# A change to a kernel

A Trainium2 kernel in raw Bass. Each change is traced through the code before it is run; then its result is given, and at the end why.

## The inputs

From the reference program:

~~~python
D_MODEL = 1024
BATCH = 1
SEQ = 256
DEPTH = 2
GRID_W = 64
CTX_LEN = 256
N_EVEN = (DEPTH + 1) // 2
N_ODD = DEPTH // 2
RMS_EPS = 1e-6
POOL_WIDTH = D_MODEL // 2
POOL_WINDOWS = (2, 4, 8, 16)
POOL_GROUP = POOL_WIDTH // len(POOL_WINDOWS)
HG_WIDTH = D_MODEL // 2
HG_HEAD_DIM = 128
HG_HEADS = HG_WIDTH // HG_HEAD_DIM
HG_CHUNK = 64
AB_IN = POOL_WIDTH + 5 * HG_WIDTH
AB_MIX = POOL_WIDTH + HG_WIDTH
ATT_HEAD_DIM = 128
ATT_HEADS = D_MODEL // ATT_HEAD_DIM
ATT_KV_HEADS = 2
ATT_GROUP = ATT_HEADS // ATT_KV_HEADS
ATT_IN = (ATT_HEADS + 2 * ATT_KV_HEADS) * ATT_HEAD_DIM
Q_BLOCK = 128
ROPE_THETA = 10000.0
FFN_HIDDEN = ((8 * D_MODEL + 3 * 256 - 1) // (3 * 256)) * 256
F32 = jnp.float32
CHUNK = 64
D_PLE = 256
N_EVEN_2 = (DEPTH + 1) // 2
N_ODD_2 = DEPTH // 2
D_FF = 2816
A_HEADS = 8
A_KV_HEADS = 2
A_GROUP = A_HEADS // A_KV_HEADS
A_HEAD_DIM = 64
A_WIDTH = A_HEADS * A_HEAD_DIM
A_KV_WIDTH = A_KV_HEADS * A_HEAD_DIM
A_WINDOW = 128
B_WIDTH = 512
B_BLOCKS = 8
def setup_inputs(seed=0):
    out = dict(first_inputs(seed))
    for name, value in second_inputs(seed + 1).items():
        if name != "x":
            out[name + "_2"] = value
    return out
def setup_inputs(seed=0):
    import zlib
    import numpy as np
    out = dict(_drawn_inputs(seed))
    spreads = {}
    factors = {'norm_g': 3.676,
     'hg_lower': 8.0,
     'hg_onorm_g': 8.0,
     'att_qnorm_g': 8.0,
     'att_knorm_g': 8.0,
     'ple_bg_2': 8.0,
     'a_sinks_2': 8.0,
     'b_conv_b_2': 4.898,
     'b_ba_2': 64.0,
     'b_bx_2': 45.448,
     'c_norm_g_2': 25.493}
    for name, (base, spread) in spreads.items():
        noise = np.random.default_rng([zlib.crc32(name.encode()), seed]).standard_normal(out[name].shape)
        drawn = base * np.exp(spread * noise) if base else spread * noise
        out[name] = jnp.asarray(drawn.astype(out[name].dtype))
    for name, factor in factors.items():
        out[name] = (out[name] * factor).astype(out[name].dtype)
    return out
~~~

## The kernel

This version passes the check below. Parts that the changes do not touch are left out, as marked.

~~~python
from contextlib import ExitStack
import numpy as np
import concourse.bass as bass
from concourse import mybir
F32 = mybir.dt.float32
F32R = mybir.dt.float32r
U8 = mybir.dt.uint8
ALU = mybir.AluOpType
ACT = mybir.ActivationFunctionType
AX = mybir.AxisListType
P = 128
D = 1024
DT = D // P
T = 256
# ... lines 15 to 24 left out
ALPHA = ALPHA2 ** 0.5
# ... lines 26 to 28 left out
STAGES = [("ada_first", 8), ("mix0_in", 12), ("ada_rest", 40), ("mix0_out", 4), ("ffn0_lat", FF_CHUNKS), ("ffn0_ctx", FF_CHUNKS),
          ("mix1_in", 6), ("mix1_out", 4), ("ffn1_lat", FF_CHUNKS),
          ("ffn2", FF_CHUNKS), ("mix2_in", 7), ("mix2_out", 4), ("ffn3", FF_CHUNKS), ("ple2", 2), ("emb2", 1), ("ple2b", 2),
          ("ffn4", FF_CHUNKS), ("mix3_in", 16), ("mix3_out", 4), ("ffn5", FF_CHUNKS), ("ple3", 2), ("emb3", 1), ("ple3b", 2)]
# ... lines 33 to 58 left out
    def mark(self, name, key=None, by=1):
        self.raised[name] = self.raised.get(name, 0) + by
        self.marks[name, key] = self.raised[name]
        return by
    def at(self, name, key=None):
        return 1 if self.counts is None else self.counts[name, key]
# ... lines 65 to 72 left out
def build(nc, stream, small, xt, consts, masks, extra, out, counts=None, stop=None, dbg=None):
    with ExitStack() as stack:
        sb = lambda name, shape, dt=F32: stack.enter_context(nc.sbuf_tensor(name, shape, dt))
        S = Signals(nc, stack, counts)
# ... lines 77 to 84 left out
        X = sb("X", [P, DT, T2])
# ... lines 86 to 89 left out
        RI = sb("RI", [P, T2])
        SM = sb("SM", [P, SMALL_COLS])
        CO = sb("CO", [P, 4 * P])
# ... lines 93 to 99 left out
        PS = stack.enter_context(nc.psum_tensor("PS", [P, 8, 512], F32))
        IDENT, ONES, ROPE, CAUSAL = (CO[:, i * P:(i + 1) * P] for i in range(4))
# ... lines 102 to 113 left out
        FFN_INDEX = {n: i for i, n in enumerate(k for k, _ in STAGES if k.startswith("ffn"))}
        SPLIT_BASE, chunks = {}, 0
        for name, count in STAGES:
            if name.startswith(("ffn", "ple")) or name in ("mix0_in", "mix2_in", "mix3_in"):
# ... lines 118 to 134 left out
        TURN_OF = {"ple2b": 2, "ple3b": 2, "ffn4": 1, "mix3_in": 1, "ffn1_lat": 2, "ffn2": 2, "mix2_in": 2}
# ... lines 136 to 161 left out
        GROUPS = DT // 2
        pair = lambda q: slice(2 * q, 2 * q + 2)
# ... lines 164 to 177 left out
        batch_of = lambda g: next(b for b, gs in enumerate(ADA_BATCHES) if g in gs)
        ends_batch = lambda g: any(g == gs[-1] for gs in ADA_BATCHES)
        def pe_ada_rows(pe, g):
            b = batch_of(g)
            row = 2 * (g - ADA_BATCHES[b][0])
            if row == 0:
                pe.matmul(PS[:, b, 0:2], ZERO[:, :], ZERO[:, 0:2], start=True, stop=False, skip_group_check=True)
            for c in range(2):
                n = ada_chunk(g) + c
                need_chunk(pe, n)
                for k in range(DT):
                    strip = slice(32 * (k % 4), 32 * (k % 4) + 32)
                    ins = pe.matmul(PS[strip, b, c * T:(c + 1) * T], CS[:, k, 30 - row:62 - row], ring[:, n % SLOTS, k * 256:(k + 1) * 256],
                                    start=False, stop=(ends_batch(g) and k >= 4), skip_group_check=True, tile_position=(0, 32 * (k % 4)))
# ... lines 192 to 217 left out
        def pe_chunks_as_features_come(pe, tag, chunks, banks):
            for i in chunks:
                pe.wait_ge(split_lo, SPLIT_BASE[tag] + i + 1)
            for k in range(DT):
                if k % 2 == 0:
                    pe.wait_ge(S["x_lo"], S.at("x_lo", (tag, k // 2)))
                for i, bank in zip(chunks, banks):
                    for j in range(2):
# ... lines 226 to 228 left out
                        pe.matmul(o, w_hi, X_HI[:, k, :], start=(k == 0 and j == 0), stop=False, skip_group_check=True)
                        pe.matmul(o, w_hi, X_LO[:, k, :], start=False, stop=False, skip_group_check=True)
                        ins = pe.matmul(o, w_lo, X_HI[:, k, :], start=False, stop=(k == DT - 1), skip_group_check=True)
                    if k == DT - 1:
                        ins.then_inc(multiplied, 1)
        def pe_chunk_split_wide(pe, i, bank, stay):
            pe.wait_ge(split_lo, SPLIT_BASE["mix0_in"] + i + 1)
            w_hi, w_lo = W0_HI[i % 3], RING_R[:, (START["mix0_in"] + i) % SLOTS, :]
            for j in range(NCH if stay else 2):
                o = PS[:, bank + j // 2, (j % 2) * 256:(j % 2 + 1) * 256] if stay else PS[:, bank + j, :]
                for k in range(DT):
                    w = slice(k * 256, (k + 1) * 256) if stay else slice(k * 256 + j * P, k * 256 + (j + 1) * P)
                    ts = slice(j * P, (j + 1) * P) if stay else BOTH
                    for n, (a, b) in enumerate(((w_hi, SQ_R), (w_hi, H_R), (w_lo, SQ_R))):
# ... lines 243 to 245 left out
        def pe_mix0_first_chunks(pe):
            base, n0 = SPLIT_BASE["mix0_in"], START["mix0_in"]
            for k in range(DT):
                if k % 2 == 0:
                    pe.wait_ge(S["x_lo"], S.at("x_lo", ("mix0_in", 1, k // 2)))
# ... lines 251 to 264 left out
        def pe_ffn(pe, tag, turn=None, sums=None):
# ... lines 266 to 269 left out
            def gate_up(i, step, steps, r):
                for half in range(2):
# ... lines 272 to 277 left out
                    for j in range(2):
                        bank = (6, 4)[half] + j
                        for k in range(DT):
                            w = slice(k * 256 + j * P, k * 256 + (j + 1) * P)
                            w_hi, w_lo = w_hi_of(tag, i + half)[:, w], RING_R[:, n % SLOTS, w]
                            pe.matmul(PS[:, bank, :], w_hi, X_PARTS[:, :, k * T:(k + 1) * T], start=(k == 0), stop=False, skip_group_check=True)
                            ins = pe.matmul(PS[:, bank, 0:T], w_lo, X_HI[:, k, :], start=False, stop=(k == DT - 1), skip_group_check=True)
                    ins.then_inc(multiplied, 1)
            def down(d, i, last, r):
                n = n0 + i
                need_split(r, i)
                for t in range(2):
                    for h in range(2):
                        o = PS[:, 2 * t + h, :]
                        for f in range(2):
                            w = slice(f * D + h * 512, f * D + (h + 1) * 512)
                            w_hi, w_lo = w_hi_of(tag, i)[:, w], RING_R[:, n % SLOTS, w]
                            ts = slice(t * P, (t + 1) * P)
                            pe.matmul(o, G_HI[:, d, f, ts], w_hi, start=False, stop=False, skip_group_check=True)
                            pe.matmul(o, G_HI[:, d, f, ts], w_lo, start=False, stop=False, skip_group_check=True)
                            ins = pe.matmul(o, G_LO[:, d, f, ts], w_hi, start=False, stop=(last and f == 1), skip_group_check=True)
                        if last and (t, h) != (1, 1):
                            ins.then_inc(S["tokens_done"], S.mark("tokens_done", (tag, t, h)))
# ... lines 301 to 307 stand in the diff
            pe_chunks_as_features_come(pe, tag, (0, 1), (4, 5))
            first = 0
            if sums:
                turn()
                gate_up(2, 1, 0, 0)
                sums()
                open_sums()
                pe.wait_ge(ffn_gated, g0 + 1)
                down(0, 4, False, 0)
                gate_up(5, 2, 0, 0)
                pe.wait_ge(ffn_gated, g0 + 2)
                down(1, 7, False, 0)
                first = 2
            else:
                open_sums()
# ... lines 323 to 344 left out
        def act_rinv(act, order, tag, cols, eps, bank=None):
            bank = norm_bank(cols) if bank is None else bank
            act.wait_ge(S["feature_sums"], S.at("feature_sums", tag))
            act.activation(RI[:, cols], PS[:, bank, 0:T], ACT.Ln, scale=1.0 / D, bias=EPS[:, eps:eps + 1]).then_inc(order.sem, order.step())
            act.wait_ge(order.sem, order.n)
            act.activation(RI[:, cols], RI[:, cols], ACT.Exp, scale=-0.5).then_inc(S["rinv"], S.mark("rinv", tag))
        def act_squares(act, tag, src, cols, after=None):
            for q in range(GROUPS):
                if after:
                    act.wait_ge(S[after[0]], S.at(after[0], (after[1], q)))
                act.activation(SQ[:, pair(q), cols], src[:, pair(q)], ACT.Square).then_inc(S["squares"], S.mark("squares", (tag, q)))
# ... lines 356 to 360 left out
        def act_round_output(act, tag, nxt, cols, gain, shift):
            for q in range(GROUPS):
                act.wait_ge(S["scaled"], S.at("scaled", (tag, q)))
# ... lines 364 to 391 left out
        def act_split_input(act, tag, x, done, after=None):
            act.wait_ge(multiplied, START[tag] - done)
            for q in range(GROUPS):
                if after:
                    act.wait_ge(S[after[0]], S.at(after[0], (after[1], q)))
                act.activation(X_HI[:, pair(q), :], x[:, pair(q), :], ACT.Identity).then_inc(S["x_hi"], S.mark("x_hi", (tag, q)))
        def dve_split_input(dve, tag, x, groups=range(DT // 2)):
            for q in groups:
                dve.wait_ge(S["x_hi"], S.at("x_hi", (tag, q)))
                dve.tensor_tensor(X_LO[:, pair(q), :], x[:, pair(q), :], X_HI[:, pair(q), :],
                                  ALU.subtract).then_inc(S["x_lo"], S.mark("x_lo", (tag, q)))
# ... lines 403 to 480 left out
        def dve_scale_output(dve, order, tag, nxt, src, cols, gain, shift, out, signal):
            dve.wait_ge(S["rinv"], S.at("rinv", tag))
            r = bc(RI[:, cols].unsqueeze(1), [P, 2, T])
            for q in range(GROUPS + 1):
                if q < GROUPS:
                    dve.tensor_tensor(SQ[:, pair(q), cols], src[:, pair(q)], r, ALU.mult).then_inc(S["scaled"], S.mark("scaled", (tag, q)))
                    dve.wait_ge(S["scaled"], S.at("scaled", (tag, q)))
# ... lines 488 to 492 left out
                if nxt and q:
                    dve.wait_ge(S[signal], S.at(signal, (tag, q - 1)))
                    dve.wait_ge(order.sem, order.n - (1 if q < GROUPS else 0))
                    dve_split_input(dve, nxt, out, (q - 1,))
        def dve_modulate(dve, order, tag, s, g, sh, nxt=None):
            c = STREAM[s]
            dve_scale_output(dve, order, tag, nxt, X[:, :, c], c, lambda k: mod_of(g, k, s), lambda k: mod_of(sh, k, s), H[:, :, c], "normed")
# ... lines 500 to 505 left out
        def pe_tokens(pe, tag, key, x, first, t, h, bank, last, ready=()):
            for i in (2 * h, 2 * h + 1):
                n = START[tag] + i
                need_chunk(pe, n)
                for k in range(DT):
                    if k in ready and i == 2 * h:
                        pe.wait_ge(S["mixer_output"], S.at("mixer_output", ready[k]))
                    ins = pe.matmul(PS[:, bank, (i % 2) * 256:(i % 2 + 1) * 256], x[:, k, first + t * P:first + (t + 1) * P],
                                    ring[:, n % SLOTS, k * 256:(k + 1) * 256], start=(i % 2 == 0 and k == 0),
                                    stop=(i % 2 == 1 and k == DT - 1), skip_group_check=True)
# ... lines 516 to 519 left out
        def pe_turn_tokens(pe, tag, tok, banks):
            for t in range(2):
# ... lines 522 to 526 left out
                for k in range(DT):
                    ins = pe.transpose(PS[:, banks[k // 2], (k % 2) * T + t * P:(k % 2) * T + (t + 1) * P], tok[:, t, k * P:(k + 1) * P], IDENT)
# ... lines 529 to 553 left out
        def dve_add_turned(dve, order, tag, banks, g, s, nxt=None):
            c = STREAM[s]
            for q in range(GROUPS + 1):
                if q < GROUPS:
                    dve.wait_ge(S["turned_back"], S.at("turned_back", (tag, q)))
                    for k in (2 * q, 2 * q + 1):
                        ins = dve.scalar_tensor_tensor(out=X[:, k, c], in0=PS[:, banks[q], (k % 2) * T:(k % 2 + 1) * T], scalar=mod_of(g, k, s),
                                                       in1=X[:, k, c], op0=ALU.mult, op1=ALU.add)
# ... lines 562 to 564 left out
                if nxt and q:
                    dve.wait_ge(S["residual"], S.at("residual", (tag, q - 1)))
                    dve.wait_ge(order.sem, order.n - (1 if q < GROUPS else 0))
                    dve_split_input(dve, nxt, X[:, :, c], (q - 1,))
            dve.wait_ge(S["residual"], S.at("residual", (tag, GROUPS - 1)))
# ... lines 570 to 614 left out
        def halves(ap, lv, which):
            return ap.rearrange("p (n two h) -> p n two h", two=2, h=1 << lv)[:, :, which, :]
        def pe_mix0(pe):
# ... lines 618 to 633 left out
            for i, (lv, d) in enumerate(STEPS):
# ... lines 635 to 650 left out
            def keys_turned(d):
                for j in range(3):
# ... lines 653 to 657 left out
                    for h in range(HEADS):
                        ins = pe.transpose(PS[:, KEY_BANKS[j], h * P:(h + 1) * P],
                                           E2[:, d, h * T2 + ORD[d][j] * P:h * T2 + (ORD[d][j] + 1) * P], IDENT)
# ... lines 661 to 686 left out
            for h in range(HEADS):
# ... lines 688 to 691 left out
                for c in range(NCH):
# ... lines 693 to 698 left out
                    for i, (a, b) in enumerate(terms):
# ... lines 700 to 721 left out
        def act_mix0(act, order):
# ... lines 723 to 727 left out
            for q in range(GROUPS):
                if q < 3:
                    act_split_chunk(act, "mix0_in", q)
                for s in (0, 1):
                    act.wait_ge(S["normed"], S.at("normed", (("mix0", s), q)))
                    act.activation(SQ_R[:, pair(q), STREAM[s]], H[:, pair(q), STREAM[s]], ACT.Identity).then_inc(S["x_hi"], S.mark("x_hi", ("mix0_in", s, q)))
# ... lines 734 to 747 left out
            for i, (lv, d) in enumerate(STEPS):
# ... lines 749 to 779 left out
        def dve_mix0(dve, order):
# ... lines 781 to 791 left out
            def keys_and_sums(d):
# ... lines 793 to 795 left out
                for h in range(HEADS):
                    bh = b[:, h * T2:(h + 1) * T2]
                    ins = dve.tensor_tensor_scan(bh, RI[:, :], bh, 0.0, ALU.mult, ALU.add)
# ... lines 799 to 801 left out
            dve.memset(RI[:, :], 1.0).then_inc(order.sem, order.step())
            dve.wait_ge(order.sem, order.n)
            dve.memset(RI.rearrange("p (n c) -> p n c", c=P)[:, :, 0:1], 0.0).then_inc(order.sem, order.step())
# ... lines 805 to 833 left out
            ident4 = bc(IDENT.unsqueeze(1), [P, NCH, P])
# ... lines 835 to 853 left out
            for i, (lv, d) in enumerate(STEPS):
# ... lines 855 to 897 left out
        def pool_mix0(pool, order):
# ... lines 899 to 921 left out
            for i, (lv, d) in enumerate(STEPS):
# ... lines 923 to 954 left out
        def pe_mix1(pe):
            n0 = START["mix1_in"]
            pe.wait_ge(S["normed"], S.at("normed", (("mix1", 0), GROUPS - 1)))
# ... lines 958 to 973 left out
            pe.wait_ge(S["normed"], S.at("normed", (("mix1", 1), GROUPS - 1)))
# ... lines 975 to 991 left out
            def values(i):
# ... lines 993 to 996 left out
                for st in range(NCH):
                    ins = pe.transpose(PS[:, 5 + i % 2, st * P:(st + 1) * P], PR[:, i % PROB_BUFS, st * P:(st + 1) * P], IDENT)
# ... lines 999 to 1024 left out
        def act_mix1(act, order):
# ... lines 1026 to 1032 left out
            act_squares(act, ("mix1", 1), X[:, :, CTX], CTX, ("residual", "ffn0_ctx"))
# ... lines 1034 to 1065 left out
        def dve_mix1(dve, order):
# ... lines 1067 to 1094 left out
            def maxima(i):
                dve.wait_ge(S["scores"], S.at("scores", i))
                dve.tensor_reduce(NEGMAX[:, i:i + 1], PS[:, SCORE_BANKS1[i % PROB_BUFS], :], AX.X, ALU.max).then_inc(order.sem, order.step())
                dve.wait_ge(order.sem, order.n)
                dve.tensor_scalar(NEGMAX[:, i:i + 1], NEGMAX[:, i:i + 1], -QUERY_SCALE, None, ALU.mult).then_inc(S["neg_max"], S.mark("neg_max", i))
            for i in range(AHEAD):
                maxima(i)
            for i in range(UNITS):
                dve.wait_ge(S["probs"], S.at("probs", i))
                dve.reciprocal(RECIP[:, i:i + 1], PSUM_OF[:, i:i + 1]).then_inc(order.sem, order.step())
                dve.wait_ge(order.sem, order.n)
                dve.tensor_scalar(PR[:, i % PROB_BUFS, :], PR[:, i % PROB_BUFS, :], RECIP[:, i:i + 1], None, ALU.mult).then_inc(S["probs_scaled"], S.mark("probs_scaled", i))
                if i + AHEAD < UNITS:
                    maxima(i + AHEAD)
                if i % 4 == 2 and i > 2:
                    take_heads(dve, i // 4 - 1)
            take_heads(dve, 3)
        def take_heads(dve, hp):
            dve.wait_ge(S["head_mixed"], S.at("head_mixed", 2 * hp + 1))
# ... lines 1114 to 1134 stand in the diff
                for k in ks:
                    ins = pe.matmul(PS[:, 2 * t + i // 2, (i % 2) * 256:(i % 2 + 1) * 256], x[:, k, t * P:(t + 1) * P],
                                    ring[:, n % SLOTS, k * 256:(k + 1) * 256], start=False, stop=(i % 2 == 1 and k == DT - 1), skip_group_check=True)
                if ks[-1] == DT - 1 and t == 0 and i % 2:
                    ins.then_inc(S["tokens_done"], S.mark("tokens_done", (tag, t, i // 2)))
                if ks[-1] == DT - 1 and t == 1:
                    ins.then_inc(multiplied, 1)
            if outputs:
                pe.wait_ge(S["mixer_output"], S.at("mixer_output", outputs[0]))
                for i in range(2):
                    need_chunk(pe, START[tag] + i)
                    for t in range(2):
                        products(i, t, range(4))
                pe.wait_ge(S["mixer_output"], S.at("mixer_output", outputs[1]))
            for i in range(4):
# ... lines 1150 to 1152 left out
        def pe_layernorm(pe, tag, tok=TOK):
            for first in (0, 4):
                for t in range(2):
                    pe.wait_ge(S["normed"], S.at("normed", (tag, t if first == 0 else 1)))
                    pe.wait_ge(S["token_high"], S.at("token_high", (tag, t if first == 0 else 1)))
                    for k in range(first, first + 4):
                        ins = pe.transpose(turned_at(k)[:, t * P:(t + 1) * P], tok[:, t, k * P:(k + 1) * P], IDENT)
# ... lines 1160 to 1165 left out
        def act_layernorm(act, order, tag, g, nxt):
# ... lines 1167 to 1179 left out
            for q in range(GROUPS):
                act.wait_ge(S["ln_out"], S.at("ln_out", (tag, q)))
                act.activation(X_HI[:, pair(q), :], XL[:, pair(q)], ACT.Identity).then_inc(S["x_hi"], S.mark("x_hi", (nxt, q)))
# ... lines 1183 to 1186 left out
        def dve_layernorm(dve, order, tag, g, nxt):
# ... lines 1188 to 1223 left out
            for q in range(GROUPS + 1):
                if q < GROUPS:
                    dve.wait_ge(S["turned_back"], S.at("turned_back", (tag, q)))
                    for k in (2 * q, 2 * q + 1):
                        ins = dve.tensor_scalar(XL[:, k], turned_at(k), ln_gain(g)(k), ln_shift(g)(k), ALU.mult, ALU.add)
# ... lines 1229 to 1231 left out
                if q:
                    dve.wait_ge(S["ln_out"], S.at("ln_out", (tag, q - 1)))
                    dve.wait_ge(order.sem, order.n - (1 if q < GROUPS else 0))
                    dve_split_input(dve, nxt, XL, (q - 1,))
# ... lines 1236 to 1256 left out
        def act_ple(act, order, l):
# ... lines 1258 to 1263 left out
            def round_up(q):
                act.wait_ge(S["ple_out"], S.at("ple_out", (l, q)))
                act.activation(X_HI[:, pair(q), :], XL[:, pair(q), :], ACT.Identity).then_inc(S["x_hi"], S.mark("x_hi", ("ffn4", q)))
# ... lines 1267 to 1269 left out
            if l == 2:
                act_split_chunk(act, "ffn4", 0, free=first + 2)
            gates(2)
            if l == 2:
                act_split_chunk(act, "ffn4", 1, free=then + 1)
                act.wait_ge(multiplied, START["ffn4"])
                round_up(0)
            gates(3)
            if l == 2:
                for q in range(1, GROUPS):
                    round_up(q)
                act_split_chunk(act, "ffn4", 2, free=START["ffn4"])
        def dve_ple(dve, order, l):
            emb = PS[:, 4:8, :].rearrange("p b (m t) -> p (b m) t", t=T)
            def add(q):
                dve.wait_ge(S["ple_gate"], S.at("ple_gate", (l, 2 * q + 1)))
                dve.tensor_tensor(SQ[:, pair(q), LAT], SQ[:, pair(q), LAT], emb[:, pair(q)], ALU.mult).then_inc(order.sem, order.step())
                dve.wait_ge(order.sem, order.n)
                dve.tensor_tensor(XL[:, pair(q)], XL[:, pair(q)], SQ[:, pair(q), LAT], ALU.add).then_inc(S["ple_out"], S.mark("ple_out", (l, q)))
# ... lines 1289 to 1292 left out
            if l == 2:
                dve_split_chunk(dve, "ffn4", 0)
            add(2)
            if l == 2:
                dve_split_chunk(dve, "ffn4", 1)
                dve_split_input(dve, "ffn4", XL, (0,))
            add(3)
            if l == 2:
                dve_split_input(dve, "ffn4", XL, (1, 2, 3))
                dve_split_chunk(dve, "ffn4", 2)
            dve.wait_ge(S["ple_out"], S.at("ple_out", (l, GROUPS - 1)))
# ... lines 1304 to 1324 left out
        def pe_mix2(pe):
            n0 = START["mix2_in"]
            for i in range(2):
                pe.wait_ge(split_lo, SPLIT_BASE["mix2_in"] + i + 1)
            for k in range(DT):
                if k % 2 == 0:
                    pe.wait_ge(S["x_lo"], S.at("x_lo", ("mix2_in", k // 2)))
                for i, j, bank in ((0, 0, 0), (1, 0, 1), (1, 1, 1)):
                    w = slice(k * 256 + j * P, k * 256 + (j + 1) * P)
                    w_hi, w_lo = w_hi_of("mix2_in", i)[:, w], RING_R[:, (n0 + i) % SLOTS, w]
                    o = PS[:, bank, j * T:(j + 1) * T]
                    pe.matmul(o, w_hi, X_HI[:, k, :], start=(k == 0 and j == 0), stop=False, skip_group_check=True)
                    pe.matmul(o, w_hi, X_LO[:, k, :], start=False, stop=False, skip_group_check=True)
                    pe.matmul(o, w_lo, X_HI[:, k, :], start=False, stop=(k == DT - 1), skip_group_check=True)
                w = slice(k * 256 + P, (k + 1) * 256)
                w_hi, w_lo = w_hi_of("mix2_in", 0)[:, w], RING_R[:, n0 % SLOTS, w]
                for t in range(2):
                    o, ts = PS[:, 0, T + t * P:T + (t + 1) * P], slice(t * P, (t + 1) * P)
                    pe.matmul(o, X_HI[:, k, ts], w_hi, start=False, stop=False, skip_group_check=True)
                    pe.matmul(o, X_LO[:, k, ts], w_hi, start=False, stop=False, skip_group_check=True)
                    ins = pe.matmul(o, X_HI[:, k, ts], w_lo, start=False, stop=(k == DT - 1), skip_group_check=True)
# ... lines 1346 to 1355 left out
            pe_chunk_split(pe, "mix2_in", 2, 2)
            pe_chunk_split(pe, "mix2_in", 3, 3)
            pe.wait_ge(S["queries_taken"], S.at("queries_taken", 1))
            scores(0)
            pe_chunk_split(pe, "mix2_in", 4, 4)
            scores(1)
            pe_chunk_split(pe, "mix2_in", 5, 5)
# ... lines 1363 to 1370 left out
            pe_chunk_split(pe, "mix2_in", 6, 6)
            for n in range(WH):
                if n % 4 == 0:
                    pe.wait_ge(S["wprobs_scaled"], S.at("wprobs_scaled", n // 4))
                if n == 2:
                    pe.wait_ge(S["gates_sigmoid"], S.at("gates_sigmoid", 1))
                if n >= 4:
                    pe.wait_ge(S["wturned"], S.at("wturned", n - 4))
                for c in range(3):
                    ins = pe.transpose(PS[:, SCORE_BANKS[n % 4], c * P:(c + 1) * P], SC[:, n, c * P:(c + 1) * P], IDENT)
                ins.then_inc(S["wturn"], S.mark("wturn", n))
            for n in range(WH):
                j, g = HEAD_AT[n] % 4, 64 * (HEAD_AT[n] // 4)
                pe.wait_ge(S["wturned"], S.at("wturned", n))
                v = lambda t: KV[:, T + t * P + g:T + t * P + g + 64]
                o = PS[g:g + 64, MIXED_BANKS[n // 4], :]
                c = (j % 2) * T
                pe.matmul(o[:, c:c + P], v(0), PTW[:, n, 0:P], start=True, stop=True)
                pe.matmul(o[:, c + P:c + T], v(0), PTW[:, n, P:2 * P], start=True, stop=False)
# ... lines 1390 to 1396 stand in the diff
            act_split_chunk(act, "mix2_in", 3)
            need_product(act, n0)
            act.activation(KV, PS[:, 0, :], ACT.Identity).then_inc(S["kv_taken"], S.mark("kv_taken"))
            for i in range(2):
                act_split_chunk(act, "mix2_in", 4 + i)
                need_product(act, n0 + 1 + i)
                act.activation(flat(QW[:, 2 * i:2 * i + 2, :]), PS[:, 1 + i, :], ACT.Identity).then_inc(S["queries_taken"], S.mark("queries_taken", i))
            act_ln_exp(act)
            act.wait_ge(S["neg_abs_lam"], S.at("neg_abs_lam"))
            act.activation(SPL[:, 1, :], SPL[:, 1, :], ACT.Exp).then_inc(order.sem, order.step())
            act.wait_ge(order.sem, order.n)
            act.activation(SPL[:, 1, :], SPL[:, 1, :], ACT.Ln, bias=EPS[:, 2:3]).then_inc(S["softplus_tail"], S.mark("softplus_tail"))
            act_split_chunk(act, "mix2_in", 6)
            for half in range(2):
                act.wait_ge(S["sink_less_max"], S.at("sink_less_max", half))
# ... lines 1412 to 1420 left out
            for g, (dst, bias) in enumerate(((GR, "b_ba"), (GI, "b_bx"))):
# ... lines 1422 to 1444 left out
        def dve_mix2(dve, order):
            n0 = START["mix2_in"]
# ... lines 1447 to 1475 left out
            def maxima(half):
# ... lines 1477 to 1480 left out
                for tt in range(2):
                    dve.tensor_reduce(MW[:, ns, tt], blocks(SC)[tt][:, ns, :], AX.X, ALU.max).then_inc(order.sem, order.step())
# ... lines 1483 to 1501 left out
            for i in range(3, 6):
                dve_split_chunk(dve, "mix2_in", i)
# ... lines 1504 to 1507 left out
            dve_split_chunk(dve, "mix2_in", 6)
# ... lines 1509 to 1574 left out
        NEGL = X[:, 0:4, CTX]
        def unit(i):
            return i // 4, slice((i % 4) * P, (i % 4 + 1) * P)
        def pe_mix3(pe):
            n0 = START["mix3_in"]
            pe_chunks_as_features_come(pe, "mix3_in", (0, 1), (0, 1))
            for j in range(2):
                for k in range(DT):
                    ins = pe.matmul(PS[0:DH, 7, j * T:(j + 1) * T], sm("w_ba")[:, k * 16 + j * 8:k * 16 + (j + 1) * 8], X[:, k, LAT],
                                    start=(k == 0), stop=(k == DT - 1))
            ins.then_inc(S["logits"], S.mark("logits"))
            def turn_side(i, src, bank):
                for u in range(4 * (i % 4), 4 * (i % 4) + 4):
                    ins = pe.transpose(PS[:, bank, unit(u)[1]], src[:, u // 2, (u % 2) * P:(u % 2 + 1) * P], IDENT)
                ins.then_inc(S["side_turned"], S.mark("side_turned", i))
            for i in range(2, 12):
                if i >= 6:
                    pe.wait_ge(S["conv3"], S.at("conv3", i - 6))
                pe_chunk_split(pe, "mix3_in", i, i % 6)
                if i == 4:
                    pe.wait_ge(S["rows3"], S.at("rows3"))
                    for c in range(2):
                        for j, src in enumerate((GROW, BROW, W8[0:DH, 0, :])):
                            ins = pe.transpose(PS[:, 7, (3 * c + j) * DH:(3 * c + j + 1) * DH], src[:, c * P:(c + 1) * P], IDENT[0:DH, 0:DH])
# ... lines 1599 to 1604 left out
            def z_chunk(i):
# ... lines 1606 to 1609 left out
                pe_chunk_split(pe, "mix3_in", i, 2 + i % 2)
            def head_sums(us):
                for j, u in enumerate(us):
                    pe.wait_ge(S["delta_squares"], S.at("delta_squares", u))
                    if u < 4:
                        pe.wait_ge(S["head_rinv"], S.at("head_rinv", ("delta", 4 + j)))
# ... lines 1616 to 1621 left out
                    pe.matmul(PS[:, SPREAD_BANKS[j], :], ONES, SQ[:, u, :], start=True, stop=True).then_inc(S["head_sums"], S.mark("head_sums", ("delta", u)))
            def spread(h):
                if h < 4:
                    pe.wait_ge(S["head_rinv"], S.at("head_rinv", ("delta", h)))
                else:
                    pe.wait_ge(S["decay_operands"], S.at("decay_operands", h - 4))
                pe.matmul(PS[:, SPREAD_BANKS[h % 4], :], bc(IDENT[0:DH, h:h + 1], [DH, P]), ROWS[0:DH, :, :], start=True, stop=True).then_inc(S["row_spread"], S.mark("row_spread", h))
# ... lines 1629 to 1657 left out
            def last_z_part(part):
                if part == 0:
                    pe.wait_ge(split_lo, SPLIT_BASE["mix3_in"] + 16)
                    pe.wait_ge(S["side_taken"], S.at("side_taken", 6))
                j = part // 2
                for k in range(4 * (part % 2), 4 * (part % 2) + 4):
                    w = slice(k * 256 + j * P, k * 256 + (j + 1) * P)
                    o, w_hi, w_lo = PS[:, 6, j * T:(j + 1) * T], w_hi_of("mix3_in", 15)[:, w], RING_R[:, (START["mix3_in"] + 15) % SLOTS, w]
# ... lines 1666 to 1671 left out
            for lv in range(INNER):
# ... lines 1673 to 1678 left out
                for g in range(2):
# ... lines 1680 to 1683 left out
                    for h in range(DH):
                        for half in (TOP, LOWER):
                            rhs = XI[half, g * DH + h, :] if lv else IDENT[half, half]
# ... lines 1687 to 1742 left out
                    col = lambda h: slice((h % 4) * P, (h % 4 + 1) * P)
                    pe.wait_ge(S["new_values_taken"], S.at("new_values_taken", (c, q)))
                    if (c, q) == (0, 1):
                        pe.wait_ge(S["inverse"], S.at("inverse", (INNER, 1, "turned")))
                    for h in hs:
                        o = PS[:, 4 + h // 2, (h % 2) * T + c * P:(h % 2) * T + (c + 1) * P]
                        v = RV[:, 1, h * P:(h + 1) * P]
                        if c:
                            pe.matmul(o, ST3[:, h * P:(h + 1) * P], QG[:, h, P:T], start=True, stop=False)
                        ins = pe.matmul(o, v, AT[:, h, c * P:(c + 1) * P], start=not c, stop=True)
                    if c == 0:
                        for h in hs:
                            ins = pe.matmul(PS[:, q, col(h)], KDEC[:, 2 * h, :], RV[:, 1, h * P:(h + 1) * P], start=True, stop=True)
                        ins.then_inc(S["state_product"], S.mark("state_product", q))
            ins.then_inc(S["delta_mixed"], S.mark("delta_mixed"))
# ... lines 1758 to 1764 stand in the diff
            act_split_chunk(act, "mix3_in", 3)
            act.wait_ge(S["logits"], S.at("logits"))
            act.activation(BROW, PS[0:DH, 7, 0:T], ACT.Sigmoid).then_inc(S["beta3"], S.mark("beta3"))
            act.activation(W8[0:DH, 1, :], PS[0:DH, 7, T:T2], ACT.Identity, bias=sm("dt_bias")[0:DH, :]).then_inc(order.sem, order.step())
            act_ln_exp(act)
            act.wait_ge(order.sem, order.n)
            act.activation(W8[0:DH, 2, :], W8[0:DH, 1, :], ACT.Abs).then_inc(order.sem, order.step())
            act.wait_ge(order.sem, order.n)
            act.activation(W8[0:DH, 2, :], W8[0:DH, 2, :], ACT.Exp, scale=-1.0).then_inc(order.sem, order.step())
            act.wait_ge(order.sem, order.n)
            act.activation(W8[0:DH, 2, :], W8[0:DH, 2, :], ACT.Ln, bias=EPS[0:DH, 2:3]).then_inc(order.sem, order.step())
            act.wait_ge(order.sem, order.n)
            act.activation(NA[:, 0:1], sm("a_log")[0:DH, :], ACT.Exp).then_inc(S["decay_rate"], S.mark("decay_rate"))
            def newest_tap(i):
                need_product(act, START["mix3_in"] + i)
# ... lines 1780 to 1795 left out
            for i in range(1, 13):
                if i < 12:
                    act_split_chunk(act, "mix3_in", i + 3)
# ... lines 1799 to 1810 left out
            for us in ((4, 5, 6, 7), (0, 1, 2, 3)):
                for j, u in enumerate(us):
                    act.wait_ge(S["head_sums"], S.at("head_sums", ("delta", u)))
                    act.activation(RN3[:, u, :], PS[:, SPREAD_BANKS[j], :], ACT.Ln, bias=EPS[:, 0:1]).then_inc(order.sem, order.step())
                act.wait_ge(order.sem, order.n)
                for u in us:
                    act.activation(RN3[:, u, :], RN3[:, u, :], ACT.Exp, scale=-0.5).then_inc(S["head_rinv"], S.mark("head_rinv", ("delta", u)))
# ... lines 1818 to 1821 left out
            for h in range(DH):
# ... lines 1823 to 1836 left out
                if h == 1:
                    act_split_chunk(act, "mix3_in", 15)
# ... lines 1839 to 1865 left out
                        zs = flat(ZS[:, 2 * u:2 * u + 2, :])
                        act.activation(zs, zs, ACT.Silu).then_inc(S["z_taken"], S.mark("z_taken", ("silu", u)))
            act_ln_exp(act)
            act.wait_ge(S["delta_mixed"], S.at("delta_mixed"))
            for u in range(4):
                act.activation(SQ[:, u, :], PS[:, 4 + u, :], ACT.Square).then_inc(S["o_squares"], S.mark("o_squares", ("delta", u)))
            for u in range(4):
                act.wait_ge(S["o_sums"], S.at("o_sums", ("delta", u)))
                act.activation(SQ[:, 4 + u, :], PS[:, u, :], ACT.Ln, scale=1.0 / P, bias=EPS[:, 0:1]).then_inc(order.sem, order.step())
                act.wait_ge(order.sem, order.n)
                act.activation(SQ[:, 4 + u, :], SQ[:, 4 + u, :], ACT.Exp, scale=-0.5).then_inc(S["o_rinv"], S.mark("o_rinv", ("delta", u)))
        def pool_mix3(pool):
            pool.wait_ge(S["ln_out"], S.at("ln_out", ("ffn4", GROUPS - 1)))
            pool.wait_ge(S["x_hi"], S.at("x_hi", ("mix3_in", GROUPS - 1)))
            for u in (4, 5, 6, 7, 0, 1, 2, 3):
# ... lines 1881 to 1886 stand in the diff
            n0 = START["mix3_in"]
            def decay_rows():
                dve.wait_ge(S["decay_rate"], S.at("decay_rate"))
                dve.tensor_scalar(NA[:, 1:2], NA[:, 0:1], -1.0, None, ALU.mult).then_inc(order.sem, order.step())
                dve.wait_ge(order.sem, order.n)
                dve.scalar_tensor_tensor(out=W8[0:DH, 3, :], in0=W8[0:DH, 1, :], scalar=0.0, in1=W8[0:DH, 2, :],
                                                   op0=ALU.max, op1=ALU.add).then_inc(order.sem, order.step())
                dve.wait_ge(order.sem, order.n)
                dve.tensor_scalar(W8[0:DH, 3, :], W8[0:DH, 3, :], NA[:, 1:2], None, ALU.mult).then_inc(order.sem, order.step())
                dve.wait_ge(order.sem, order.n)
                dve.memset(W8[0:DH, 1, :], 1.0).then_inc(order.sem, order.step())
                dve.wait_ge(order.sem, order.n)
                for c in range(2):
                    cs = slice(c * P, (c + 1) * P)
                    dve.tensor_tensor_scan(GROW[:, cs], W8[0:DH, 1, cs], W8[0:DH, 3, cs], 0.0, ALU.mult, ALU.add).then_inc(order.sem, order.step())
# ... lines 1902 to 1905 left out
            for i in range(12):
                dve_split_chunk(dve, "mix3_in", i + 3)
# ... lines 1908 to 1923 left out
                if i == 1:
                    for half in (TOP, LOWER):
                        dve.tensor_copy(DIAG[half], IDENT[half, half]).then_inc(order.sem, order.step())
# ... lines 1927 to 1929 left out
            for u in (4, 5, 6, 7, 0, 1, 2, 3):
                dve.wait_ge(S["head_rinv"], S.at("head_rinv", ("delta", u)))
# ... lines 1932 to 1965 left out
            for h in range(1, DH):
                if h == 2:
                    dve_split_chunk(dve, "mix3_in", 15)
# ... lines 1969 to 2027 left out
            for u in range(4):
                dve.wait_ge(S["o_rinv"], S.at("o_rinv", ("delta", u)))
# ... lines 2030 to 2032 left out
                dve.wait_ge(order.sem, order.n)
                dve.wait_ge(S["z_taken"], S.at("z_taken", ("silu", u)))
                ins = dve.tensor_tensor(o, o, ZS[:, 2 * u:2 * u + 2, :], ALU.mult)
                if u % 2:
                    ins.then_inc(S["mixer_output"], S.mark("mixer_output", 3 if u == 3 else "first heads"))
                else:
                    ins.then_inc(order.sem, order.step())
        block = stack.enter_context(nc.Block())
        PARTS = ["mix0", "layer0", "mix1", "layer1", "preffn2", "mix2", "layer2", "preffn3", "mix3", "layer3"]
        AFTER = {"mix0": "mix0_out", "layer0": "ffn0_ctx", "mix1": "mix1_out", "layer1": "ffn1_lat", "preffn2": "ffn2",
                 "mix2": "mix2_out", "layer2": "ple2b", "preffn3": "ffn4", "mix3": "mix3_out", "layer3": "ple3b"}
        LASTUSE = START[AFTER[stop or "layer3"]] + dict(STAGES)[AFTER[stop or "layer3"]]
        go = lambda part: stop is None or PARTS.index(part) <= PARTS.index(stop)
        def dve_rest(dve, order):
# ... lines 2047 to 2054 stand in the diff
            dve_rms_tokens(dve, order, "mix1_post", 0, LOW, TOK1[0], need_tokens(dve, "mix1_out", "mix1_post", OUT_LAST))
            dve_add_turned(dve, order, "mix1_post", HIGH, LAYER1 + G_MIXOUT, 0)
            dve_modulate(dve, order, "ffn1_pre", 0, LAYER1 + G_FFN, LAYER1 + SH_FFN, "ffn1_lat")
            dve_split_chunk(dve, "ffn1_lat", 2)
            dve_ffn(dve, "ffn1_lat")
            for i in range(2):
                dve_split_chunk(dve, "ffn2", i)
            dve_rms_tokens(dve, order, "ffn1_lat", 0, LOW, TOK1[0], need_tokens(dve, "ffn1_lat", "ffn1_lat", FFN_LAST))
            dve_add_turned(dve, order, "ffn1_lat", TURN_BANKS, LAYER1 + G_FFNOUT, 0, "ffn2")
            dve_split_chunk(dve, "ffn2", 2)
            for l in (2, 3):
                if not go(f"preffn{l}"):
                    return
                dve_ffn(dve, f"ffn{2 * l - 2}")
                dve_layernorm(dve, order, f"ffn{2 * l - 2}", 3 * (l - 2), f"mix{l}_in")
# ... lines 2070 to 2079 left out
        def _(sp):
            sp.dma_start(SM[:, :], small).then_inc(S["small_loaded"], S.mark("small_loaded", by=16))
            sp.dma_start(CO[:, :], consts).then_inc(S["consts_loaded"], S.mark("consts_loaded", by=16))
            sp.dma_start(X[:, :, :], xt).then_inc(S["x_loaded"], S.mark("x_loaded", by=16))
# ... lines 2084 to 2091 left out
            if stop:
                sp.wait_ge(S["finished"], S.at("finished"))
                sp.dma_start(out, X[:, :, :]).then_inc(S["stored"], S.mark("stored", by=16))
            else:
                for q in range(GROUPS):
                    sp.wait_ge(S["ple_out"], S.at("ple_out", (3, q)))
                    sp.dma_start(out[:, pair(q), :], XL[:, pair(q), :]).then_inc(S["stored"], S.mark("stored", by=16))
# ... lines 2099 to 2101 left out
        def _(pe):
# ... lines 2103 to 2106 left out
            pe.wait_ge(S["selector"], S.at("selector", 3))
# ... lines 2108 to 2123 left out
            pe_ffn(pe, "ffn2")
            pe_layernorm(pe, "ffn2")
# ... lines 2126 to 2131 left out
            pe_ffn(pe, "ffn3")
            pe_embedding(pe, 2, range(0, 2))
            pe_layernorm(pe, "ffn3")
# ... lines 2135 to 2138 left out
            pe_ffn(pe, "ffn4")
            pe_layernorm(pe, "ffn4")
# ... lines 2141 to 2146 left out
            pe_ffn(pe, "ffn5")
            pe_embedding(pe, 3, range(0, 2))
            pe_layernorm(pe, "ffn5")
# ... lines 2150 to 2152 left out
        def _(act):
# ... lines 2154 to 2161 left out
            for s in (0, 1):
                act_squares(act, ("mix0", s), X[:, :, STREAM[s]], STREAM[s])
# ... lines 2164 to 2171 left out
            act_squares(act, ("ffn0_pre", 0), X[:, :, LAT], LAT, ("residual", ("mix0_post", 0)))
# ... lines 2173 to 2176 left out
            def normalise_before(tag, s, after):
                act_squares(act, tag, X[:, :, STREAM[s]], STREAM[s], ("residual", after))
# ... lines 2179 to 2193 left out
            act_squares(act, "ffn1_pre", XL, LAT, ("residual", "mix1_post"))
# ... lines 2195 to 2198 left out
            for i in range(2):
                act_split_chunk(act, "ffn2", i, free=START["ffn2"] - 2 + i)
            act_rms_tokens(act, order, "ffn1_lat", 0, LOW, TOK1[0])
            act_split_input(act, "ffn2", XL, 0, ("residual", "ffn1_lat"))
            act_split_chunk(act, "ffn2", 2)
# ... lines 2204 to 2218 left out
        def _(dve):
# ... lines 2220 to 2223 left out
            for q in range(4):
                strip = slice(32 * q, 32 * q + 32)
                dve.tensor_copy(SEL[strip, :], IDENT[strip, strip]).then_inc(S["selector"], S.mark("selector", q))
            for i, v in enumerate((RMS_EPS, 4 * LN_EPS, 1.0, LN_EPS)):
# ... lines 2228 to 2241 left out
            for s in (0, 1):
                dve.wait_ge(S["rinv"], S.at("rinv", ("mix0", s)))
                r = bc(RI[:, STREAM[s]].unsqueeze(1), [P, 2, T])
                for q in range(GROUPS):
                    dve.tensor_tensor(SQ[:, pair(q), STREAM[s]], X[:, pair(q), STREAM[s]], r, ALU.mult).then_inc(S["scaled"], S.mark("scaled", (("mix0", s), q)))
# ... lines 2247 to 2249 left out
            dve.wait_ge(S["scaled"], S.at("scaled", (("mix0", 1), GROUPS - 1)))
            for q in range(GROUPS + 1):
                for s in (0, 1) if q < GROUPS else ():
# ... lines 2253 to 2257 left out
                for s in (0, 1) if q else ():
                    dve.wait_ge(S["x_hi"], S.at("x_hi", ("mix0_in", s, q - 1)))
                    dve.wait_ge(S["normed"], S.at("normed", (("mix0", s), q - 1)))
                    dve.wait_ge(order.sem, order.n - (2 if q < GROUPS else 0))
                    at = H_R[:, pair(q - 1), STREAM[s]], H[:, pair(q - 1), STREAM[s]], SQ_R[:, pair(q - 1), STREAM[s]]
                    dve.tensor_tensor(*at, ALU.subtract).then_inc(S["x_lo"], S.mark("x_lo", ("mix0_in", s, q - 1)))
# ... lines 2264 to 2289 left out
            dve.memset(TMP[:, 62:63], 0.0).then_inc(S["finished"], S.mark("finished"))
        @block.gpsimd
        def _(pool):
            order = Order(S["pool_order"])
            pool_mix0(pool, order)
            if not go("mix1"):
                return
            pool.wait_ge(S["residual"], S.at("residual", (("mix0_post", 1), GROUPS - 1)))
            pool.dma_start(AR[:, 7168:7680], extra["rope"]).then_inc(S["rope_loaded"], S.mark("rope_loaded", by=16))
            pemb = PEMB.rearrange("p l k t -> p (l k t)")
            if not go("mix2"):
                return
            pool.wait_ge(S["normed"], S.at("normed", (("mix1", 1), GROUPS - 1)))
            pool.dma_start(NEGL, extra["negl"]).then_inc(S["negm_loaded"], S.mark("negm_loaded", by=16))
# ... lines 2304 to 2318 stand in the diff
    a = a.reshape(*a.shape[:-1], a.shape[-1] // P, P)
    return np.ascontiguousarray(np.moveaxis(a, -1, 0))
def chunks_in(w):
    k, n = w.shape
    return w.reshape(k // P, P, n // 256, 256).transpose(2, 1, 0, 3).reshape(n // 256, P, -1)
def chunks_out(w):
    return w.reshape(w.shape[0] // 256, 2, P, D).transpose(0, 2, 1, 3).reshape(-1, P, 2 * D)
def chunks_ffn(wg, wu, wd):
    g, u, d = chunks_in(wg), chunks_in(wu), chunks_out(wd)
    order = [g[0], u[0]]
    for i in range(1, FF_STEPS):
        order += [g[i], u[i], d[i - 1]]
    return np.stack(order + [d[FF_STEPS - 1]])
def shape_constants():
    eye, ones = np.eye(P, dtype=np.float32), np.ones((P, P), np.float32)
# ... lines 2334 to 2360 left out
    for half, (at, keys) in enumerate(((0, P), (P, T))):
# ... lines 2362 to 2372 left out
def lay_out(inputs):
# ... lines 2374 to 2396 left out
    parts["mix2_in"] = chunks_in(np.concatenate([w[:, 512:768], w[:, :512][:, perm], w[:, 768:]], 1))
    wo = g["ab_w_out_2"][0]
    parts["mix2_out"] = chunks_in(np.concatenate([wo[:512][perm], wo[512:]], 0))
    parts["mix3_in"] = chunks_in(g["c_w_in_2"][0][:, :4096])[[8, 9, 10, 11, 4, 5, 6, 7, 0, 1, 2, 3, 12, 13, 14, 15]]
# ... lines 2401 to 2428 left out
    for i, name in enumerate(("b_wa_2", "b_wx_2")):
# ... lines 2430 to 2451 left out
~~~

## The check

Each version is built for the chip and then run in the instruction-level simulator with its race detector on. The run must end, and the outputs must be finite and agree with the reference within bounds. A version can fail by a data race, a semaphore race, a deadlock, NaN or inf, wrong values, a read of memory that it has not written, or a refusal by the build. The simulator fills memory that was never written with NaN and refuses most reads of bytes that still belong to an earlier tile.

## Change 1, to the kernel above

~~~diff
--- before.py
+++ after.py
@@ -301,7 +301,7 @@
                 ins.then_inc(multiplied, 1)
             def open_sums():
                 if tag in ("ffn2", "ffn3", "ffn4", "ffn5"):
-                    pe_residual_into_tokens(pe, 1)
+                    pe_residual_into_tokens(pe, tag)
                 else:
                     for b in range(4):
                         pe.matmul(PS[:, b, 0:2], ZERO[:, :], ZERO[:, 0:2], start=True, stop=False, skip_group_check=True)
@@ -1114,21 +1114,25 @@
             dve.tensor_copy(CAT1[:, 2 * hp:2 * hp + 2, :].rearrange("p a b -> p (a b)"), PS[:, (7, 0)[hp % 2], :]).then_inc(S["heads_taken"], S.mark("heads_taken", hp))
         ACC = PS[:, 0:4, :].rearrange("p b (m t) -> p (b m) t", t=T)
         XL = X[:, :, LAT]
-        SCALED_IDENT = [RI[:, i * P:(i + 1) * P] for i in range(2)]
         STATS = RI[:, 256:280].rearrange("p (t n) -> p t n", t=2)
         MEANVAR = RI[:, 280:284].rearrange("p (t n) -> p t n", t=2)
         RSTD, NEGMEAN = RI[:, 284:286], RI[:, 286:288]
         TOK = SQ[:, 0:4, :].rearrange("p a b -> p (a b)").rearrange("p (t n) -> p t n", t=2)
         TURN_BANKS = (6, 7, 2, 3)
         turned_at = lambda k: PS[:, TURN_BANKS[k // 2], (k % 2) * T:(k % 2 + 1) * T]
-        def pe_residual_into_tokens(pe, which, sums_read=()):
-            pe.wait_ge(S["selector"], S.at("selector", ("scaled", 1)))
+        def pe_residual_into_tokens(pe, tag, sums_read=()):
             for t in range(2):
                 if sums_read:
                     pe.wait_ge(S["o_rinv"], S.at("o_rinv", sums_read[t]))
                 for k in range(DT):
-                    pe.matmul(PS[:, 2 * t + k // 4, (k % 4) * P:(k % 4 + 1) * P], X[:, k, T + t * P:T + (t + 1) * P], SCALED_IDENT[which],
-                              start=(k % 4 == 0), stop=False, skip_group_check=True)
+                    if t == 0 and k % 2 == 0:
+                        pe.wait_ge(S["x_scaled"], S.at("x_scaled", (tag, k // 2)))
+                    pe.matmul(PS[:, 2 * t + k // 4, (k % 4) * P:(k % 4 + 1) * P], X[:, k, T + t * P:T + (t + 1) * P], IDENT,
+                              start=(k % 4 == 0), stop=False, is_transpose=True, skip_group_check=True)
+        def pool_scale_residual(pool, tag, factor):
+            for q in range(GROUPS):
+                pool.wait_ge(S["x_lo"], S.at("x_lo", (tag, q)))
+                pool.tensor_scalar(XL[:, pair(q), :], XL[:, pair(q), :], factor, None, ALU.mult).then_inc(S["x_scaled"], S.mark("x_scaled", (tag, q)))
         def pe_out_tokens(pe, tag, x, outputs=None):
             def products(i, t, ks):
                 n = START[tag] + i
@@ -1390,7 +1394,7 @@
                 ins = pe.matmul(o[:, c + P:c + T], v(1), PTW[:, n, 2 * P:KEYS], start=False, stop=True)
                 if n % 4 == 3:
                     ins.then_inc(S["wmixed"], S.mark("wmixed", n // 4))
-            pe_residual_into_tokens(pe, 0)
+            pe_residual_into_tokens(pe, "mix2_in")
             pe_out_tokens(pe, "mix2_out", CAT2, ("attention", 2))
         def act_mix2(act, order):
             n0 = START["mix2_in"]
@@ -1758,7 +1762,7 @@
             for u in range(4):
                 pe.wait_ge(S["o_squares"], S.at("o_squares", ("delta", u)))
                 pe.matmul(PS[:, u, :], ONES, SQ[:, u, :], start=True, stop=True).then_inc(S["o_sums"], S.mark("o_sums", ("delta", u)))
-            pe_residual_into_tokens(pe, 0, (("delta", 1), ("delta", 3)))
+            pe_residual_into_tokens(pe, "mix3_in", (("delta", 1), ("delta", 3)))
             pe_out_tokens(pe, "mix3_out", OD, ("first heads", 3))
         def act_mix3(act, order):
             n0 = START["mix3_in"]
@@ -1881,6 +1885,9 @@
                 pool.wait_ge(S["conv_silu"], S.at("conv_silu", u if u >= 4 else 8 + u))
                 x = QKV[:, 2 * u:2 * u + 2, :]
                 pool.tensor_tensor(SQ[:, u, :].rearrange("p (a b) -> p a b", a=2), x, x, ALU.mult).then_inc(S["delta_squares"], S.mark("delta_squares", u))
+            pool.wait_ge(S["logits"], S.at("logits"))
+            pool_scale_residual(pool, "mix3_in", ALPHA)
+            pool.wait_ge(S["x_scaled"], S.at("x_scaled", ("mix3_in", GROUPS - 1)))
             need_product(pool, START["mix3_in"] + 15)
             pool.memset(XTF[LOWER, :, 0:64], 0.0).then_inc(S["zeros"], S.mark("zeros", "corner"))
         def dve_mix3(dve, order):
@@ -2047,8 +2054,6 @@
             if not go("mix1"):
                 return
             dve_modulate(dve, order, ("mix1", 1), 1, LAYER1 + G_MIX, LAYER1 + SH_MIX)
-            for i, c in enumerate((ALPHA, 2 * ALPHA)):
-                dve.tensor_scalar(SCALED_IDENT[i], IDENT, c, None, ALU.mult).then_inc(S["selector"], S.mark("selector", ("scaled", i)))
             dve_mix1(dve, order)
             for i in range(2):
                 dve_split_chunk(dve, "ffn1_lat", i)
@@ -2304,15 +2309,20 @@
             pool.wait_ge(S["residual"], S.at("residual", ("ffn1_lat", GROUPS - 1)))
             pool.dma_start(BIAS.rearrange("p h n -> p (h n)"), extra["bias"]).then_inc(S["bias_loaded"], S.mark("bias_loaded", by=16))
             pool.dma_start(H[:, 0:2, :].rearrange("p a b -> p (a b)"), extra["wax"]).then_inc(S["gates_loaded"], S.mark("gates_loaded", by=16))
+            pool_scale_residual(pool, "ffn2", 2 * ALPHA)
+            pool_scale_residual(pool, "mix2_in", ALPHA)
             pool.wait_ge(S["mixer_output"], S.at("mixer_output", 2))
             pool.dma_start(pemb, extra["pt"]).then_inc(S["emb_loaded"], S.mark("emb_loaded", 2, by=16))
+            pool_scale_residual(pool, "ffn3", 2 * ALPHA)
             if not go("mix3"):
                 return
+            pool_scale_residual(pool, "ffn4", 2 * ALPHA)
             pool_mix3(pool)
             if not go("layer3"):
                 return
             pool.wait_ge(S["delta_mixed"], S.at("delta_mixed"))
             pool.dma_start(pemb, extra["pt"]).then_inc(S["emb_loaded"], S.mark("emb_loaded", 3, by=16))
+            pool_scale_residual(pool, "ffn5", 2 * ALPHA)
         return S.marks
 def tiles(a):
     a = np.asarray(a)
~~~

### Trace

1. Hunks in order.
 - `open_sums`: passes `tag` instead of index 1 for ffn2 to ffn5; PS banks 0 to 3.
 - Helper hunk: removes `SCALED_IDENT` (RI columns 0 to 255) and the wait on `selector` ("scaled", 1). Adds waits on a new semaphore `x_scaled`. The matmuls now take `IDENT` with `is_transpose=True`. `pool_scale_residual` rewrites `XL` in place.
 - `pe_mix2` and `pe_mix3`: pass "mix2_in" and "mix3_in".
 - `pool_mix3`: adds a wait on `logits`, the scaling, and a wait on its own `x_scaled`.
 - `dve_rest`: removes the two writes of `SCALED_IDENT`.
 - GpSimd main program: adds scalings for ffn2, mix2_in, ffn3, ffn4 and ffn5.

2. Factors. The old list was `(ALPHA, 2 * ALPHA)`. Index 1 served the ffn tags and index 0 served mix2 and mix3. The new calls give 2·ALPHA for ffn2, ffn3, ffn4 and ffn5, and ALPHA for mix2_in and mix3_in. All six residual calls have a matching scaling. Each one scales a fresh `XL`, provided `XL` is rewritten between tags: ffn2 works on the `dve_add_turned` result, mix2_in and mix3_in on the layernorm output `XL[:, k]`, ffn4 on the `ple_out` value. The call giving ffn3 and ffn5 their input is left out, but the printed layernorm writes all of `XL` and then splits it under `nxt`. No value is scaled twice.

3. Columns. PE reads `X[:, k, T + t * P:...]`, that is 256 to 383 and 384 to 511. `XL = X[:, :, LAT]`, and the old logits and residual code treats that half as the latent stream. The NEGL load goes to `X[:, 0:4, CTX]`, the other half. `pair(q)` covers k = 2q and 2q+1, and PE waits for q = k // 2 at k = 0, 2, 4, 6 when t is 0. The t = 1 pass reads only groups already waited for.

4. Does Pool overwrite `XL` while the split still reads it? `dve_split_input` reads `x[:, pair(q), :]` and then raises `x_lo` on (tag, q). Before that it waits `x_hi` on (tag, q), raised by the ACT instruction that read the same pair into `X_HI`. Pool waits `x_lo` for that same q, so both readers have completed. For ffn4, `round_up` plays ACT's part, after `ple_out`. The count: four increments per tag, all from DVE in queue order, so no foreign increment can meet the wait.

5. Are there further readers of `XL` after the split? In mix3, `pe_mix3` reads `X[:, k, LAT]` for the logits, with the last matmul raising `logits`. Pool has `pool.wait_ge(S["logits"], ...)` before the scaling, and the Trainium skill states on its TensorE page that matmuls complete in program order, so that one increment covers all sixteen. In mix2 the printed products use `X_HI` and `X_LO`. The PLE add reads `XL` before writing `ple_out`; `x_hi` for ffn4 waits on that, so it precedes the scaling. `act_squares` on `XL` ends with ffn1_pre. The output DMA reads `XL` after `ple_out` of layer 3, later than every scaling.

6. Next writers of `XL`: does layernorm's write race with Pool or with PE's transposes? Layernorm writes after `turned_back`, raised by PE transposes that follow the residual in PE order, and PE itself waited for each `x_scaled`. The chain Pool, PE, DVE is closed for all four groups.

7. Order inside the residual. In ffn2, `pe_chunks_as_features_come` waits every `x_lo` of the tag before `open_sums`. Pool then only needs its own queue to arrive. Before ffn2 its queue holds a wait on `residual` ("ffn1_lat", 3) and two DMA issues, all earlier than or equal to PE's need.

8. Can the Pool queue deadlock? The sequence is: ffn2, mix2_in, wait `mixer_output` 2, pemb DMA, ffn3, ffn4, `pool_mix3`, wait `delta_mixed`, pemb DMA, ffn5.
 - mix2_in needs `x_lo` of mix2_in, produced by DVE after ffn2's layernorm, which needs only ffn2's scaling. That is earlier in the queue.
 - `mixer_output` 2 belongs to mix2, whose PE residual needs only mix2_in.
 - `emb_loaded` 2 is issued before Pool waits for ffn3, so `pe_embedding(pe, 2, ...)` after `pe_ffn(pe, "ffn3")` does not need ffn3's successor.
 - ffn4's split depends on the ple2 stage, which consumes the already loaded pemb.
 - `pool_mix3`'s first wait, on `ln_out` ("ffn4", 3), follows the ffn4 scaling.
 - `delta_mixed` does not depend on ffn5.
 No cycle appears.

9. Inside `pool_mix3`, the scaling comes after the eight `delta_squares` and before the `XTF` memset. `logits` is raised right after mix3's first two chunks, and `x_lo` earlier still. Neither depends on `zeros` "corner". The PE residual of mix3 waits x_scaled, raised before `need_product(... + 15)`, so the late chunk cannot hold it.

10. `x_scaled` semaphore. All increments are by Pool, four per tag, order ffn2 (1 to 4), mix2_in (5 to 8), ffn3 (9 to 12), ffn4 (13 to 16), mix3_in (17 to 20), ffn5 (21 to 24). PE's waits come in the same tag order. Could an earlier increment be late when a later one lands? Consecutive scalings within a tag each wait `x_lo`, and the Trainium skill says in its GPSIMD page that completion is joined over all eight cores; the PSUM page calls the GpSimd queue strict FIFO. Each new tag's `x_lo` lies behind a PE wait on the previous tag. The `Signals` constructor is left out, so how it makes the new name is unseen.

11. Pool instruction legality. The operand is SBUF fp32, [128, 2, 256], in place, with an immediate and no PSUM. Each core reads and writes its own sixteen partitions, and no Pool instruction reads another core's bytes.

12. Transpose in an accumulation group. For t = 0, k = 0 `start=True` clears bank 0's bits and writes columns 0 to 127; k = 1, 2, 3 find clear bits, overwrite and set them; k = 4 opens bank 1. t = 1 does banks 2 and 3. Later products with `start=False` must add. Does the transpose set bits? The Trainium skill's PSUM page says an fp32 transpose did set them, and the never-accumulates rule covers 1- and 2-byte elements only. X and `IDENT` are fp32, and so is PS. Each 128-column block is transposed once, so nothing relies on a transpose adding. The operand order, X then `IDENT`, is the `in.T @ identity` form of the existing `pe.transpose` calls. Every column of banks 0 to 3 has its bit set before the first product.

13. The mix3 banks: `o_sums` writes PS banks 0 to 3, and the residual still waits `o_rinv` on ("delta", 1) for banks 0 and 1 and ("delta", 3) for banks 2 and 3. ACT raises them after reading those banks. That wait survives unchanged.

14. Removed items. `selector` ("scaled", i) has no other printed waiter; `selector` 0 to 3 remain, with PE waiting on 3. `IDENT` comes from `CO`, loaded long before. RI columns 0 to 255 lose only a writer, while STATS at 256 onward is untouched.

15. Weighing. Nothing found fails. The riskiest access is Pool's in-place write in mix3, closed by `pool.wait_ge(S["logits"], S.at("logits"))` together with the `x_lo` wait. The remaining doubt is how the builder and simulator treat an unstopped fp32 transpose as the opening of a group. The forecast is a pass.

Verdict before the run: it passes the check (chance of passing: 80 in 100).

### Result

The version passed the check. It also gave the right result on a Trainium2 chip.

## Why change 1 passed

A near version failed with a data race:

~~~text
RaceCondition: Serialization hazard (Pool instruction with Q7 core 4 writing SBUF partitions 64-79 then Pool instruction with Q7 core 0 writing SBUF partitions 64-79): the earlier instruction is Pool instruction #88 and engine Pool is only synchronized with Pool instructions through #84 when the current instruction issues; two Q7 cores both reading, or both writing, the same 16 SBUF partitions at the same time can corrupt data and hang the Pool engine (seen on trn2 hardware). Make the Pool engine wait for the earlier instruction's completion before it issues the current one.
Earlier instruction:
[cut]
~~~

From that version to this one:

~~~diff
--- before.py
+++ after.py
@@ -1888,4 +1888,5 @@
             pool.wait_ge(S["logits"], S.at("logits"))
             pool_scale_residual(pool, "mix3_in", ALPHA)
+            pool.wait_ge(S["x_scaled"], S.at("x_scaled", ("mix3_in", GROUPS - 1)))
             need_product(pool, START["mix3_in"] + 15)
             pool.memset(XTF[LOWER, :, 0:64], 0.0).then_inc(S["zeros"], S.mark("zeros", "corner"))
~~~

The weakest place is in `pool_mix3`, where the last in-place scaling is followed on GpSimd by `pool.memset(XTF[LOWER, :, 0:64], 0.0)`. The two write different tensors, but that does not separate them: the cores of a Pool instruction count from its operand's start partition. The scaling starts at partition 0, so core 4 writes partitions 64-79. The memset starts at 64 (`LOWER` is not printed; the message fits this), so core 0 writes them.

The line that closes it is `pool.wait_ge(S["x_scaled"], S.at("x_scaled", ("mix3_in", GROUPS - 1)))`. The near version lacks only that line, and its message names a core 4 write then a core 0 write on 64-79, with #88 unfinished and Pool synchronized through #84. The gap of four fits the four scalings, so #88 is likely the last of them and the later instruction the memset.

`need_product(pool, START["mix3_in"] + 15)` does not stand in for it: it concerns PE's product, and PE waits on `x_scaled` for mix3 only later, in the residual.

The rule comes from the message: the Pool engine must wait for the earlier instruction's completion. The Trainium skill's GPSIMD page agrees that consecutive Pool instructions are no barrier between cores, though it describes stale reads. The version also gave the right result on the chip; no chip run of the near version is shown.

The trace in hindsight. The forecast was right, mainly through steps 4 to 8, 12 and 13, which close the `XL` readers, the queue order and the accumulation bits. One clause is inexact: step 14 says that RI columns 0 to 255 lose only a writer, but the diff also removes their reader, the residual matmuls on `SCALED_IDENT[which]`; the conclusion there is unharmed. The real risk was missed, however: step 1 lists the wait on Pool's own `x_scaled`, yet no later step says what it protects. Step 9 places the scaling before the memset without comparing their start partitions, and step 11 examines only the scaling's core map. Step 15 then names the in-place write as the riskiest access. The result settles step 15's doubt: the fp32 transpose that opens a group is accepted by build and simulator, and the chip's result was right. Step 10 noted that the `Signals` constructor is left out; step 9 rested on the unprinted body of `need_product`.

To carry over. When an instruction is added on GpSimd, compare its start partition with those of its Pool neighbours, even where the tensors differ. If the starts differ and both instructions read, or both write, overlapping partitions, look for a wait or an explicit drain that covers the earlier instruction's completion before the later one issues.
